# Transformer block with retention, gated mixing and a convolutional feed-forward layer

A Trainium2 kernel in Tile, and a series of changes to it. Each change is traced through the code, then its result is given.

The kernel runs one block on 512 rows of width 1024, as four row tiles of 128 partitions. Weight blocks stream through `raw` tiles, all but the first piece of block 0 on the sync queue, and Scalar and Vector split them into high and low F32R parts, in `w4` tiles or, for six resident blocks, in `blk` tiles; a product of such parts is three matmuls (high by high, high by low, low by high) accumulated in one of eight PSUM banks. Several stages use seven-product block forms, whose sums and differences Vector and GpSimd prepare. The down projection makes two passes of `DP` trips plus four whole rows of blocks, and a last loop normalises each row tile, adds the `x1` residual and stores to `out`. Tile dependencies and the slots of the tags `blk`, `two`, `tmp`, `raw`, `w4` and `ps` order the engines, with `tc.issue_after` edges placing some instructions behind others on one engine.

## The inputs

The reference program's inputs, by name, type and shape:

~~~text
x: float32 [1, 512, 1024]
g_pre_mix: float32 [1024]
w_in: float32 [1024, 7168]
ret_decay_logit: float32 [2, 4]
sgu_ln_g: float32 [1024]
sgu_ln_b: float32 [1024]
w_spatial: float32 [4, 128, 128]
b_spatial: float32 [4, 128]
w_ret_o: float32 [1024, 1024]
w_sgu_o: float32 [1024, 1024]
w_out: float32 [1024, 1024]
g_post_mix: float32 [1024]
g_pre_ffn: float32 [1024]
w_up: float32 [1024, 5632]
conv_w: float32 [3, 5632]
conv_b: float32 [5632]
w_down: float32 [2816, 1024]
g_post_ffn: float32 [1024]
~~~

## The kernel

This version passes the check below. Parts that the changes do not touch are left out, as marked.

~~~python
from contextlib import ExitStack, nullcontext
import numpy as np
import concourse.bass as bass
import concourse.tile as tile
from concourse import mybir
from concourse.masks import make_identity
from concourse._compat import with_exitstack
F32 = mybir.dt.float32
F32R = mybir.dt.float32r
AF = mybir.ActivationFunctionType
ALU = mybir.AluOpType
P = 128
D = 1024
S = 512
NT = S // P
KD = D // P
DFF = 2816
NF = DFF // P
H = 4
DK = 128
DV = 256
EPS = 1e-6
NW = 146
U0, GATE0, GATE1 = 32, 40, 72
LOOK = 4
NBLK = 60
WARM = 18
RES_OUT = 6
DOWN0 = NW - NF
DP = 9
WHOLE = NF - 2 * DP
EAGER = 5
WIDE = 7
ADDED = (0, 2)
UP0 = DOWN0 - 2 * NF
EARLY = 4
COUPLES = [(i, i + 1) for i in range(4, 20, 2)]
PRE, LNG, LNB = 0, 8, 16
CW, CB = 24, 24 + 3 * 2 * NF
DEC = CB + 2 * NF
NPAR = DEC + 8
@with_exitstack
def tile_block(ctx: ExitStack, tc, xT, x, wall, par, cs, wsp, bsp, gpost, gpre, gffn, out):
    nc = tc.nc
    sb = ctx.enter_context(tc.tile_pool(name="sb", bufs=1))
    pp = ctx.enter_context(tc.tile_pool(name="pp", bufs=8, space=bass.MemoryType.PSUM))
    dp_ = ctx.enter_context(tc.tile_pool(name="dp", bufs=1, space=bass.MemoryType.DRAM))
    uid = [0]
    def nm(s):
        uid[0] += 1
        return f"{s}_{uid[0]}"
    def blk(dt=F32, n="blk", shape=(P, S)):
        return sb.tile(list(shape), dt, tag="blk", bufs=NBLK, name=nm(n))
    def two(dt=F32R, n="two"):
        return sb.tile([P, 2 * S], dt, tag="two", bufs=8, name=nm(n))
    def tmp(n="tmp", shape=(P, S)):
        return sb.tile(list(shape), F32, tag="tmp", bufs=6, name=nm(n))
    def halves(n):
        return [blk(n=n), blk(n=n)]
    def small(n, w, bufs=2):
        return sb.tile([P, w], F32, tag=n, bufs=bufs, name=nm(n))
    def ps(shape=(P, S)):
        return pp.tile(list(shape), F32, tag="ps", name=nm("ps"))
    def const(n, shape):
        return sb.tile(list(shape), F32, tag=n, bufs=1, name=n)
    def copy(o, i):
        nc.scalar.activation(out=o, in_=i, func=AF.Copy)
    def as32(t):
        return t.bitcast(F32)
    def split(hi, lo, src):
        copy(hi, src)
        return nc.vector.tensor_sub(lo, src, as32(hi))
    RES1 = NW - 22 - 44
    RES0 = RES1 - RES_OUT
    FORMS = ("B11", "B21", "T1", "T2", "T3", "T4", "B22")
    units = []
    i = 0
    while i < NW:
        pair = [(f, i) for f in FORMS]
        if U0 <= i < GATE0:
            units += pair
            i += 2
        elif GATE0 <= i < GATE1:
            units += pair[:4] + [("blk", i + 2)] + pair[4:] + [("blk", i + 3)]
            i += 4
        elif i == UP0 + 2 * COUPLES[0][0]:
            for a, b in COUPLES:
                pair = [(f, UP0 + 2 * a) for f in FORMS]
                units += pair[:4] + [("blk", UP0 + 2 * b)] + pair[4:] + [("blk", UP0 + 2 * b + 1)]
            i = UP0 + 2 * COUPLES[-1][1] + 2
        elif i == DOWN0:
            for _ in range(2):
                pairs = [[("q", i + j), ("t", i + j)] for j in range(DP)]
                whole = [[("blk", i + DP)], [("blk", i + DP + 1)]]
                for u in pairs[:4] + whole[:1] + pairs[4:6] + whole[1:] + pairs[6:] if i == DOWN0 else pairs + whole:
                    units += u
                i += DP + WHOLE // 2
        else:
            units.append(("blk", i))
            i += 1
    w_ready, w_pos, w_held, w_raw, w_low, w_behind = {}, [0, 0], [0], {}, {}, []
    def raw_tile():
        return sb.tile([P, 1024], F32, tag="raw", bufs=4, name=nm("raw"))
    def slot(n, at=0, w=1024):
        return sb.tile([P, 1088], F32R, tag="w4", bufs=9, name=nm(n))[:, at : at + w]
    def w_block(i):
        raw = raw_tile() if i else raw0
        resident = RES0 <= i < RES1
        if i > 0:
            nc.sync.dma_start(raw, wall[i])
        if resident:
            hi, lo = [], []
            for c in range(2):
                h_, l_ = blk(F32R, "wh"), blk(F32R, "wl")
                split(h_, l_, raw[:, c * S : (c + 1) * S])
                hi.append(h_)
                lo.append(l_)
        else:
            at = 48 if i >= DOWN0 else 16 if UP0 <= i < UP0 + EARLY else 0
            hi, lo = slot("wh", at), slot("wl", at)
            if i == 0:
                pieces = [slice(0, P), slice(P, S), slice(S, 2 * S)]
                for f in pieces:
                    if f.start:
                        nc.sync.dma_start(raw[:, f], wall[i, :, f])
                    (nc.vector.tensor_copy if f.start == 0 else copy)(hi[:, f], raw[:, f])
                for f in pieces:
                    nc.vector.tensor_sub(lo[:, f], raw[:, f], as32(hi[:, f]))
            else:
                split(hi, lo, raw)
        return hi, lo
    def w_form(form, i):
        if form == "B11":
            a, b = raw_tile(), raw_tile()
            nc.sync.dma_start(a, wall[i])
            nc.sync.dma_start(b, wall[i + 1])
            w_raw["B11"], w_raw["B12"] = a[:, :S], a[:, S:]
            w_raw["B22"], w_raw["B21"] = b[:, :S], b[:, S:]
        elif form == "T1":
            t = raw_tile()
            w_raw["T1"], w_raw["T2"], w_raw["T3"], w_raw["T4"] = t[:, :S], t[:, S:], w_raw["B12"], t[:, S:]
            nc.vector.tensor_add(w_raw["T1"], w_raw["B11"], w_raw["B12"])
            nc.vector.tensor_add(w_raw["T3"], w_raw["B12"], w_raw["B22"])
            nc.gpsimd.tensor_tensor(out=w_raw["T2"], in0=w_raw["T1"], in1=w_raw["B22"], op=ALU.add)
        elif form == "T4":
            nc.gpsimd.tensor_tensor(out=w_raw["T4"], in0=w_raw["T2"], in1=w_raw["B21"], op=ALU.add)
        w = slot("wf", 0, 1088)
        head = form in FORMS[:4]
        at = S + 16 if (i == GATE0 if head else i == U0) or U0 < i < GATE0 else S + 48
        hi, lo = w[:, at : at + S], w[:, 16 : S + 16]
        split(hi, lo, w_raw[form])
        return hi, lo
    def w_down(form, i):
        if form == "q":
            raw = w_raw["q"] = raw_tile()
            nc.sync.dma_start(raw, wall[i])
            raw = raw[:, : 3 * 256]
        else:
            b, raw = w_raw["q"], raw_tile()
            two = "p (n c) -> p n c"
            with tc.issue_after(w_behind[0]) if w_behind and i > DOWN0 + DP + WHOLE // 2 + 1 else nullcontext():
                nc.vector.tensor_tensor(
                    out=raw[:, :512].rearrange(two, n=2), in0=b[:, :512].rearrange(two, n=2),
                    in1=b[:, None, 768:].to_broadcast([P, 2, 256]), op=ALU.add,
                )
                nc.vector.tensor_add(raw[:, 512:768], raw[:, :256], b[:, 256:512])
                nc.vector.tensor_add(raw[:, 768:], raw[:, 512:768], b[:, 512:768])
        w = 768 if form == "q" else 1024
        hi, lo = slot("dh", 16 if i == DOWN0 else 48, w), slot("dl", 48, w)
        if w_behind:
            copy(hi, raw)
            with tc.issue_after(w_behind[0]):
                nc.vector.tensor_sub(lo, raw, as32(hi))
        else:
            w_low[form, i] = split(hi, lo, raw).ins
        return hi, lo
    def w_unit(u):
        return w_block(u[1]) if u[0] == "blk" else (w_down if u[0] in "qt" else w_form)(*u)
    def w_size(u):
        return 2 if u[0] in ("blk", "q", "t") else 1
    def w_next():
        u = units[w_pos[1]]
        w_ready[w_pos[1]] = w_unit(u)
        w_pos[1] += 1
        return w_size(u)
    def w_get(look=LOOK, most=99):
        i = w_pos[0]
        w_pos[0] += 1
        room = 2 * look + (2 if w_size(units[i]) == 2 else 0)
        n = sum(w_size(u) for u in units[i : w_pos[1]])
        while w_pos[1] < len(units) and (w_pos[1] <= i or n + w_size(units[w_pos[1]]) <= min(most, max(room, 9 if look == LOOK else 0))):
            n += w_next()
        return w_ready.pop(i)
    def mm3(o, ah, al, bh, bl, start, stop):
        nc.tensor.matmul(o, ah, bh, start=start, stop=False)
        nc.tensor.matmul(o, ah, bl, start=False, stop=False)
        nc.tensor.matmul(o, al, bh, start=False, stop=stop)
    part = const("part", [P, NPAR + 16])[:, :NPAR]
    nc.scalar.dma_start(part, par)
    raw0 = raw_tile()
    nc.scalar.dma_start(raw0[:, 0:P], wall[0, :, 0:P])
    wact = const("wact", [P, 16])
    warm = blk(n="warm", shape=(P, P))
    nc.vector.memset(warm, 0.0)
    w16 = warm.bitcast(mybir.dt.bfloat16)
    copy(wact, warm[:, 0:16])
    def col(i):
        return part[:, i : i + 1]
    xh, xl, xp2, xg = [], [], [], {}
    def load_x(k):
        t = tmp("xT")
        nc.sync.dma_start(t, xT[k])
        if k % 2 == 0:
            xp2.append((two(n="xh"), two(n="xl")))
        h_, l_ = (a[:, k % 2 * S : (k % 2 + 1) * S] for a in xp2[-1])
        nc.scalar.activation(out=h_, in_=t, func=AF.Copy, scale=col(PRE + k))
        xh.append(h_)
        xl.append(l_)
        return t
    def x_low(k, t):
        nc.vector.scalar_tensor_tensor(
            out=xl[k], in0=t, scalar=col(PRE + k), in1=as32(xh[k]), op0=ALU.mult, op1=ALU.subtract
        )
    def x_scaled(k, t):
        xg[k] = blk(n="xg")
        nc.scalar.activation(out=xg[k], in_=t, func=AF.Copy, scale=col(PRE + k))
    hold = raw_tile()
    nc.vector.memset(hold[:, 0:16], 0.0)
    qk = [ps() for _ in range(8)]
    for _ in range(WARM):
        nc.tensor.matmul(qk[7][:, 0 : 2 * P], w16[:, 0:P], w16, start=True, stop=True)
    xts = []
    for k in range(KD):
        xt = load_x(k)
        xts.append(xt)
        if k:
            x_low(k, xt)
        if k == 2:
            copy(hold[:, 0:16], as32(xl[1])[:, 0:16])
        wh, wl = w_get(1 if k < 4 else LOOK)
        if k == 0:
            x_low(k, xt)
            for half in range(2):
                for a, b in ((wh, xh), (wl, xh), (wh, xl)):
                    for m in range(4 * half, 4 * half + 4):
                        nc.tensor.matmul(
                            qk[m], a[:, m * P : (m + 1) * P], b[0], start=a is wh and b is xh, stop=False
                        )
            continue
        if k > 1 and (k - 2) % 4 < 2:
            x_scaled(k - 2, xts[k - 2])
        for m in range(8):
            c = slice(m * P, (m + 1) * P)
            mm3(qk[m], wh[:, c], wl[:, c], xh[k], xl[k], False, k == KD - 1)
    T0, T1 = slice(0, 256), slice(256, 512)
    forms = {n: [] for n in ("S1", "S2", "S3", "S4")}
    def x_forms(k, a=None, b=None, forms=forms):
        a, b = a or xg[k], b or xg[k + 4]
        s_ = blk(n="xs")
        nc.vector.tensor_sub(s_[:, T0], a[:, T1], b[:, T1])
        nc.vector.tensor_sub(s_[:, T1], s_[:, T0], a[:, T0])
        nc.vector.tensor_sub(a[:, T0], a[:, T0], a[:, T1])
        nc.vector.tensor_add(a[:, T1], b[:, T0], s_[:, T1])
        for names, s_ in (("S1", "S2"), s_), (("S3", "S4"), a):
            h_, l_ = blk(F32R, "sh"), blk(F32R, "sl")
            split(h_, l_, s_)
            for n, t in zip(names, (T0, T1)):
                forms[n].append((h_[:, t], l_[:, t]))
    ident = const("ident", [P, P])
    make_identity(nc, ident)
    ones = const("ones", [P, P])
    nc.gpsimd.memset(ones, 1.0)
    wst = blk(n="wst")
    nhalf = const("nhalf", [P, 16])
    nc.gpsimd.memset(nhalf, -0.5)
    def rsqrt(o, v, scale, w):
        t = small("rs", 16, 4)
        nc.gpsimd.tensor_scalar(
            out=t[:, :w], in0=v, scalar1=scale, scalar2=EPS, op0=ALU.mult, op1=ALU.add
        )
        nc.gpsimd.tensor_tensor(out=o, in0=t[:, :w], in1=nhalf[:, :w], op=ALU.pow)
    ss = const("ss", [P, 16])
    for t in range(NT):
        for n in range(2):
            xt = blk(n="x0")
            nc.sync.dma_start(xt, x[t, :, n * S : (n + 1) * S])
            nc.scalar.activation(
                out=xt, in_=xt, func=AF.Square, accum_out=ss[:, 4 * n + t : 4 * n + t + 1]
            )
    nc.vector.tensor_add(ss[:, :NT], ss[:, :NT], ss[:, NT : 2 * NT])
    rstd = const("rstd", [P, NT])
    rsqrt(rstd, ss[:, :NT], 1.0 / D, NT)
# ... lines 293 to 339 left out
    v.tensor_mul(sinr, sinr, rbc)
    def iota(o, pattern, base, mult):
        nc.gpsimd.iota(
            o, pattern=pattern, base=base, channel_multiplier=mult,
            allow_small_or_imprecise_dtypes=True,
        )
    (dp, dn), (xp, xn) = halves("dd"), halves("xx")
    def clip(o, i, op):
        v.tensor_scalar(out=o, in0=i, scalar1=0.0, scalar2=None, op0=op)
# ... lines 349 to 364 left out
    def powers(o, p, n, h):
        v.tensor_scalar(out=o, in0=p, scalar1=lg[:, h : h + 1], scalar2=None, op0=ALU.mult)
        v.scalar_tensor_tensor(
            out=o, in0=n, scalar=lg[:, 4 + h : 5 + h], in1=o, op0=ALU.mult, op1=ALU.add
        )
        nc.scalar.activation(out=o, in_=o, func=AF.Exp)
        return o
    def rotary(m):
        a, b = blk(n="rot"), tmp("rb")
        v.tensor_mul(a, raw[m], cosr)
        v.tensor_mul(b[0:64], raw[m][64:128], sinr[64:128])
        v.tensor_mul(b[64:128], raw[m][0:64], sinr[0:64])
        v.tensor_add(a, a, b)
        return a
    def parts(src, n):
        h_, l_ = blk(F32R, n), blk(F32R, n)
        split(h_, l_, src)
        return h_, l_
    hd = {}
    def prep(h):
        k = rotary(4 + h)
        kp = parts(k, "k")
        q = rotary(h)
        qp = parts(q, "q")
        xi = powers(tmp("xi"), xp, xn, h)
        v.tensor_mul(q, q, xi)
        hd[h] = [qp, kp, parts(q, "qx"), k]
    def k_rows(h):
        k = hd[h][3]
        p = ps()
        for t in range(NT):
            nc.tensor.transpose(p[:, t * P : (t + 1) * P], k[:, t * P : (t + 1) * P], ident)
        kt = tmp("kt")
        v.tensor_mul(
            kt.rearrange("p (t d) -> p t d", t=NT),
            p.rearrange("p (t d) -> p t d", t=NT),
            zt[:, h, :, None].to_broadcast([P, NT, P]),
        )
        hd[h][3] = parts(kt, "kz")
    def t_group():
        acc = [ps() for _ in range(NT)]
        for kp in range(4):
            wh, wl = w_get()
            for t in range(NT):
                c = slice(t * P, (t + 1) * P)
                for kk in range(2):
                    k = 2 * kp + kk
                    f = slice(kk * S, (kk + 1) * S)
                    nc.tensor.matmul(acc[t], xh[k][:, c], wh[:, f], start=k == 0, stop=False)
                    nc.tensor.matmul(acc[t], xh[k][:, c], wl[:, f], start=False, stop=False)
                    nc.tensor.matmul(acc[t], xl[k][:, c], wh[:, f], start=False, stop=k == KD - 1)
            yield acc
    vh, vl = {}, {}
    def v_evac(acc, nh):
        for t in range(NT):
            h_, l_ = blk(F32R, "vh"), blk(F32R, "vl")
            nc.scalar.activation(out=h_, in_=acc[t], func=AF.Copy, scale=rstd[:, t : t + 1])
            v.scalar_tensor_tensor(
                out=l_, in0=acc[t], scalar=rstd[:, t : t + 1], in1=as32(h_),
                op0=ALU.mult, op1=ALU.subtract,
            )
            vh[t, nh], vl[t, nh] = h_, l_
# ... lines 427 to 449 left out
    def states(h):
        nh, e = h // 2, slice((h % 2) * DV, (h % 2 + 1) * DV)
        kh, kl = hd[h][3]
        s = ps()
        for d in range(2):
            for i in range(2):
                t = 2 * d + i
                c = slice(t * P, (t + 1) * P)
                mm3(s[:, d * DV : (d + 1) * DV], kh[:, c], kl[:, c], vh[t, nh][:, e], vl[t, nh][:, e],
                    i == 0, i == 1)
        return parts(s, "st")
    def values(h, sm, st):
# ... lines 462 to 486 left out
        for n in range(NT):
            ot = o_sb[n, nh][:, e]
            v.tensor_scalar(
                out=ot, in0=ot, scalar1=mv[:, n, h, 0:1], scalar2=orstd[:, h, n : n + 1],
                op0=ALU.subtract, op1=ALU.mult,
            )
    svz = {}
# ... lines 494 to 496 left out
    def sv_evac(acc, nh):
        for t in range(NT):
            z = blk(n="sv")
            nc.scalar.activation(
                out=z, in_=acc[t], func=AF.Gelu_apprx_tanh, scale=rstd[:, t : t + 1]
            )
            v.bn_stats(out=sst[:, t, nh, :], in_=z)
            svz[t, nh] = z
        if nh == 1:
            for t in range(NT):
                v.bn_aggr(out=smv[:, t, :], in_=sst[:, t].rearrange("p a b -> p (a b)"))
            rsqrt(srstd, smv[:, :, 1], 1.0, NT)
    def sv_norm():
        for t in range(NT):
            for q in range(2):
                z = svz[t, q]
                v.tensor_scalar(
                    out=z, in0=z, scalar1=smv[:, t, 0:1], scalar2=srstd[:, t : t + 1],
                    op0=ALU.subtract, op1=ALU.mult,
                )
    ogh, ogl = [], []
    def transposed(src, hi, lo):
        for f in range(4):
            p = ps()
            for t in range(NT):
                nc.tensor.transpose(p[:, t * P : (t + 1) * P], src[t][:, f * P : (f + 1) * P], ident)
            h_, l_ = blk(F32R, "gh"), blk(F32R, "gl")
            split(h_, l_, p)
            hi.append(h_)
            lo.append(l_)
    def g_evac(acc, nh):
        for t in range(NT):
            g = tmp("g")
            nc.scalar.activation(out=g, in_=acc[t], func=AF.Silu, scale=rstd[:, t : t + 1])
            v.tensor_mul(o_sb[t, nh], o_sb[t, nh], g)
    def g_turn(nh):
        transposed([o_sb[t, nh] for t in range(NT)], ogh, ogl)
    for h in range(H):
        gen = t_group()
        k_rows(h)
        sm = scores(h)
        acc = next(gen)
        st = states(h)
        next(gen)
        if h + 1 < H:
            prep(h + 1)
        values(h, sm, st)
        for _ in gen:
            pass
        (v_evac, sv_evac, sv_evac, g_evac)[h](acc, (1, 0, 1, 0)[h])
    for n, acc in enumerate(t_group()):
        if n == 0:
            g_turn(0)
        if n < 2:
            for k in (n + 2, n + 6):
                t = tmp("xT")
                nc.gpsimd.dma_start(t, xT[k])
                x_scaled(k, t)
            x_forms(n + 2)
    sv_norm()
    g_evac(acc, 1)
    def f_block(ah, al, n, between=None):
        wh, wl = w_get()
        o = ps()
        for k in range(n):
            if between and k == n // 2:
                between()
            c = slice(k * P, (k + 1) * P)
            mm3(o, wh[:, c], wl[:, c], ah[k], al[k], k == 0, k == n - 1)
        return o
    def x_act(k, t):
        return xh[k][:, t], xl[k][:, t]
    class Pair:
        def __init__(self, func, alloc, act=x_act, forms=forms, scale=None):
            self.func, self.t, self.scale = func, [alloc(), alloc()], scale
            self.act, self.forms = act, forms
            self.b = [ps() for _ in range(3)]
        def product(self, b, act, first, w=None):
            wh, wl = w or w_get()
            o = self.b[b][:, T0]
            for k in range(4):
                c = slice(k * P, (k + 1) * P)
                h_, l_ = act(k)
                for n, (w_, a_) in enumerate(((wh, h_), (wh, l_), (wl, h_))):
                    nc.tensor.matmul(
                        o, w_[:, c], a_, start=first and k == n == 0, stop=k == 3 and n == 2,
                        skip_group_check=True,
                    )
            return o
        def x(self, first, t):
            return lambda k: self.act(first + k, t)
        def s(self, n):
            return lambda k: self.forms[n][k]
        def part1(self):
            c0, c1 = self.t
            o = self.product(0, self.x(0, T0), True)
            copy(c0[:, T0], o)
            o = self.product(1, self.x(4, T0), True)
            v.tensor_add(c0[:, T0], o, c0[:, T0])
            self.product(2, self.s("S1"), True)
            o = self.product(0, self.s("S2"), False)
            copy(c1[:, T0], o)
            if self.scale is not None:
                v.tensor_mul(c0[:, T0], c0[:, T0], self.scale[:, T0])
        def part2(self):
            c0, c1 = self.t
            o = self.product(0, self.s("S3"), False)
            copy(c1[:, T1], o)
            v.tensor_sub(c1[:, T1], self.b[2][:, T0], c1[:, T1])
            self.w = w_get(), w_get()
        def part3(self):
            c0, c1 = self.t
# ... lines 609 to 623 left out
    def row_sums():
        rw = ps()
        nc.tensor.matmul(rw, ones, wst, start=True, stop=True)
        copy(rws, rw)
# ... lines 628 to 640 left out
    def mix(j):
# ... lines 642 to 669 left out
        yl.append(l_)
    def gated_pair(ah, al, late=None):
        p = Pair(AF.Sigmoid, lambda: tmp("sig"), scale=rbc)
        p.part1()
        if late:
            late.part3()
        o = [f_block(ah, al, KD)]
        p.part2()
        o.append(f_block(ah, al, KD, p.part3))
        return zip(o, p.t)
# ... lines 680 to 696 left out
    def bcast(src, n):
        t = halves(n)
        for i in range(2):
            nc.gpsimd.dma_start(t[i], src[None, i * S : (i + 1) * S].to_broadcast([P, S]))
        return t
    class Down:
        def __init__(self, ah, al, nk, res):
            self.a, self.nk, self.res = (ah, al), nk, res
            self.acc = [[ps(), ps()] for _ in range(NT)]
            for k in range(nk - res):
                wh, wl = w_get()
                for t in range(NT):
                    for n in range(2):
                        f = slice(n * S, (n + 1) * S)
                        self.mms(t, k, n, wh[:, f], wl[:, f])
            self.held = [w_get() for _ in range(res)]
        def mms(self, t, k, n, bh, bl):
            c = slice(t * P, (t + 1) * P)
            ah, al = self.a[0][k][:, c], self.a[1][k][:, c]
            o = self.acc[t][n]
            nc.tensor.matmul(o, ah, bh, start=k == 0, stop=False)
            nc.tensor.matmul(o, ah, bl, start=False, stop=False)
            nc.tensor.matmul(o, al, bh, start=False, stop=k == self.nk - 1)
        def finish(self, t, n):
            for i, (wh, wl) in enumerate(self.held):
                self.mms(t, self.nk - self.res + i, n, wh[n], wl[n])
            return self.acc[t][n]
    def mean_square(q, i, p):
        j = tmp("junk")[:, : p.shape[-1]]
        nc.scalar.activation(out=j, in_=p, func=AF.Square, scale=D ** -0.5, accum_out=q[:, i : i + 1])
    def row_scale(q):
        s_, o = small("qs", 1, 4), small("qr", 1, 4)
        i = v.scalar_tensor_tensor(
            out=s_, in0=q[:, 0:1], scalar=EPS, in1=q[:, 1:2], op0=ALU.add, op1=ALU.add
        )
        nc.gpsimd.tensor_tensor(out=o, in0=s_, in1=nhalf[:, 0:1], op=ALU.pow)
        return o, i
# ... lines 734 to 736 left out
    x1 = [[dp_.tile([P, S], F32, tag=f"x1_{t}{n}", name=f"x1_{t}{n}") for n in range(2)] for t in range(NT)]
    def norms(t, acc):
# ... lines 739 to 756 left out
        return xt, q
    def scaled(xt, q):
        sc, _ = row_scale(q)
        zs = []
        for n in range(2):
            z = tmp("xn")
            v.scalar_tensor_tensor(
                out=z, in0=xt[n], scalar=sc, in1=gpf[n], op0=ALU.mult, op1=ALU.mult
            )
            zs.append(z)
        return zs
# ... lines 768 to 784 left out
    def h2(k, t):
        return tuple(h[k // 2][:, k % 2, t] for h in (h2h, h2l))
    h2forms = {n: [None] * 4 for n in ("S1", "S2", "S3", "S4")}
    def h2_parts(n, i, src):
        h_, l_ = blk(F32R, "sh"), blk(F32R, "sl")
        split(h_, l_, src)
        for j in range(2):
            f = slice(j * 256, (j + 1) * 256)
            h2forms[n][2 * i + j] = h_[:, f], l_[:, f]
    def h2_sums(i):
        a0, b0, a1, b1 = h2r[0][i], h2r[0][i + 2], h2r[1][i], h2r[1][i + 2]
        v.tensor_sub(b1, a1, b1)
        v.tensor_sub(a1, a0, a1)
        v.tensor_sub(a0, b1, a0)
        v.tensor_add(b0, b0, a0)
        for n, t in zip(("S1", "S2", "S3", "S4"), (b1, a0, a1, b0)):
            h2_parts(n, i, t)
    def h2_block(w, o, q, between=None):
        wh, wl = w
        for k in range(KD):
            if between and k == KD // 2:
                between()
            c = slice(k * P, (k + 1) * P)
            mm3(o[:, q], wh[:, c], wl[:, c], *h2(k, q), k == 0, k == KD - 1)
    def up_block(between=None):
        (wh, wl), o = w_get(), ps()
        for k in range(KD):
            if between and k == KD // 2:
                between()
            c = slice(k * P, (k + 1) * P)
            mm3(o, wh[:, c], wl[:, c], *h2(k, slice(0, S)), k == 0, k == KD - 1)
        return o
    early_w, early_o = [], []
    def early(e, q, between=None):
        if q == 0:
            early_w.append(w_get(1))
            early_o.append(ps())
        h2_block(early_w[e], early_o[e], (T0, T1)[q], between)
# ... lines 823 to 856 left out
    def gated(ca, cb):
        nc.scalar.activation(out=ca, in_=ca, func=AF.Gelu_apprx_tanh)
        gp.append(blk(n="gp"))
        v.tensor_mul(gp[-1], ca, cb)
    def two_parts(t, wide=False):
        if wide:
            w = two(n="fw")
            h_, l_ = w[:, :S], w[:, S:]
        else:
            h_, l_ = blk(F32R, "fh"), blk(F32R, "fl")
        split(h_, l_, t)
        return h_, l_
    def down_forms(j):
        a, b = gp[2 * j], gp[2 * j + 1]
        first = blk(F32R, "fa")
        split(first[:, T0], first[:, T1], a[:, T0])
        s_ = blk(n="fs")
        v.tensor_sub(s_[:, T0], a[:, T1], b[:, T1])
        v.tensor_sub(s_[:, T1], s_[:, T0], a[:, T0])
        v.tensor_sub(a[:, T0], a[:, T0], a[:, T1])
        v.tensor_add(a[:, T1], b[:, T0], s_[:, T1])
        bh, bl = two_parts(b, j >= WIDE)
        sh, sl = two_parts(s_, j >= WIDE)
        th, tl = two_parts(a, j >= WIDE)
        dforms.append({
            "A11": (first[:, T0], first[:, T1]), "A12": (bh[:, T0], bl[:, T0]), "A22": (bh[:, T1], bl[:, T1]),
            "S1": (sh[:, T0], sl[:, T0]), "S2": (sh[:, T1], sl[:, T1]),
            "S3": (th[:, T0], tl[:, T0]), "S4": (th[:, T1], tl[:, T1]),
        })
    def tile_done(i, o):
        gated(*(conv(t, 2 * i + s_) for s_, t in enumerate(o)))
        if i < COUPLES[-1][1]:
            if i in (7, 11, 13, 17):
                down_forms(len(dforms))
        elif len(dforms) < EAGER:
            down_forms(len(dforms))
    couples = dict(COUPLES)
    i = 0
    while i < NF:
        if i in couples:
            p = Pair(None, lambda: tmp("c"), h2, h2forms)
            p.part1()
            o = [up_block()]
            p.part2()
            o.append(up_block(p.part3))
            tile_done(i, p.t)
            tile_done(i + 1, o)
            i += 2
        else:
            o = []
            for e in (2 * i, 2 * i + 1):
                o.append(early_o[e] if e < EARLY else up_block())
            if i < 2:
                h2_sums(i)
                w_next()
            tile_done(i, o)
            i += 1
    UNITS = (("q", 0, "A11"), ("q", 2, "A12"), ("q", 1, "S4"), ("t", 0, "S1"), ("t", 2, "S2"), ("t", 1, "S3"), ("t", 3, "A22"))
    M1, M2, M3, M5, M6, M7, M4, M8 = range(8)
    whole = []
    def products(m, j, steps={}, one=False):
        for n, (unit, at, act) in enumerate(UNITS):
            if n in (0, 3):
                wh, wl = w_get(most=9 if one and j == DP - 1 else 99)
            if j == 0 and n not in m:
                m[n] = ps()
            f = slice(at * 256, (at + 1) * 256)
            ah, al = dforms[j][act]
            for t in range(2):
                c = slice(t * P, (t + 1) * P)
                o = m[n][:, t * 256 : (t + 1) * 256]
                for i, (a_, w_) in enumerate(((ah, wh), (ah, wl), (al, wh))):
                    nc.tensor.matmul(
                        o, a_[:, c], w_[:, f], start=j == t == i == 0,
                        stop=j == DP - 1 and i == 2 and n not in (M2, M3, M4), skip_group_check=True,
                    )
            steps.get(n, lambda: None)()
    def add_whole(m, t, g, w, last=False, banks=(0, 1)):
        wh, wl = w
        c = slice(t * P, (t + 1) * P)
        for n in banks:
            b = ((M2, M3), (M4, M8))[t // 2][n]
            o = m[b][:, (t % 2) * 256 : (t % 2 + 1) * 256]
            for k in range(2):
                f = slice(k * S + n * 256, k * S + (n + 1) * 256)
                ah, al = whole[2 * g + k]
                for i, (a_, w_) in enumerate(((ah, wh), (ah, wl), (al, wh))):
                    nc.tensor.matmul(
                        o, a_[:, c], w_[:, f], start=b == M8 and t == 2 and g == k == i == 0,
                        stop=last and k == 1 and i == 2, skip_group_check=True,
                    )
    m = {}
    m[M8] = ps()
    later = (("w", 0), ("w", 1), ("f", 5), ("w", 2), ("f", 6), ("w", 3), ("f", 7), ("f", 8))
    c11, c12, c21, c22 = c4 = [blk(n="c") for _ in range(4)]
    e1, e3, uu, yy = tmp("e1"), tmp("e3"), tmp("uu"), tmp("yy")
    def after7():
        v.tensor_add(e1, m[M7], uu)
        v.tensor_sub(yy, m[M5], e1)
        w_behind.append(v.tensor_sub(c12, m[M5], uu).ins)
    def after4(yy=yy):
        v.tensor_add(c21, m1[M4], e0)
        v.tensor_add(c12, c12, e3)
        v.tensor_add(c22, c22, yy)
    steps = {
        M1: lambda: copy(e1, m[M1]),
        M2: lambda: v.tensor_add(c11, m[M2], e1),
        M3: lambda: copy(e3, m[M3]),
        M6: lambda: v.tensor_add(uu, m[M6], e1), M7: after7,
    }
    for j in range(DP):
        products(m, j, steps if j == DP - 1 else {}, True)
        if j + 1 < DP:
            with tc.issue_after(w_low["t", DOWN0 + j + 1]):
                for kind, i in {0: later[:1], 1: later[1:3], 2: later[3:4], 3: later[4:6], 4: later[6:7], 5: later[7:]}.get(j, ()):
                    if kind == "w":
                        whole.append(two_parts(gp[2 * DP + i], i > 1))
                    else:
                        down_forms(i)
        if j in (3, 5):
            w = w_get()
            for t in range(NT):
                add_whole(m, t, j // 2 - 1, w, j == 5)
            if j == 5:
                copy(c22, m[M8])
    gpf = bcast(gffn, "gpf")
    qn = [small("q", 4, 4) for _ in range(NT)]
    zg = []
    def first_share(t):
        zg.append(blk(n="zg"))
        for i in range(2):
            src = c4[2 * (t // 2) + i][:, (t % 2) * 256 : (t % 2 + 1) * 256]
            j = tmp("junk")
            nc.scalar.activation(out=j[:, :256], in_=src, func=AF.Square, scale=D ** -0.5, accum_out=qn[t][:, 2 + i : 3 + i])
            v.tensor_mul(zg[t][:, i * 256 : (i + 1) * 256], src, gpf[0][:, i * 256 : (i + 1) * 256])
        v.tensor_add(qn[t][:, 0:1], qn[t][:, 2:3], qn[t][:, 3:4])
    m1, e0 = m, e1
    m = {n: m[o] for n, o in ((M1, M8), (M2, M1), (M3, M2), (M5, M3), (M6, M6), (M7, M5), (M4, M7), (M8, M4))}
    e1, uu, xx, yy = (blk(n="e") for _ in range(4))
    def after6():
        v.tensor_add(uu, m[M6], e1)
        v.tensor_sub(xx, m[M5], uu)
    def after7():
        v.tensor_add(uu, m[M7], uu)
        v.tensor_sub(yy, m[M5], uu)
    steps = {M1: lambda: copy(e1, m[M1]), M6: after6, M7: after7}
    for j in range(DP):
        products(m, j, steps if j == DP - 1 else {})
        if j == 0:
            w_behind.clear()
            after4()
        if 1 < j < 2 + NT:
            first_share(j - 2)
    ww = [w_get(), w_get()]
    whole_rows = (0, 512), (512, 1024)
    PIECES = [whole_rows, ((0, 256), (256, 512), (512, 1024)), whole_rows, ((0, 512), (512, 768), (768, 1024))]
    def rows(t, sc, z, xt, some=(0, 1, 2)):
        last = t == NT - 1
        for i, (a, b) in enumerate(PIECES[t]):
            if i not in some or a == 0 and t in ADDED:
                continue
            f = slice(a % S, a % S + b - a)
            o = z[a // S][:, f]
            v.scalar_tensor_tensor(
                out=o, in0=o, scalar=sc, in1=xt[a // S][:, f], op0=ALU.mult, op1=ALU.add
            )
            (nc.scalar if last and i == 1 else nc.sync).dma_start(out[t, :, a:b], o)
    xs = {}
    for t in (0, 2, 1, 3):
        if t == NT - 1:
            x3 = raw_tile()
            xs[t] = [x3[:, :S], x3[:, S:]]
        else:
            xs[t] = halves("x1")
        for n in range(1 if t in ADDED else 0, 2):
            nc.sync.dma_start(xs[t][n], x1[t][n])
    wait = None
    for t in (0, 2, 1, 3):
        last = t == NT - 1
        xt = xs[t]
        if last:
            for n in range(2):
                for g in range(2):
                    add_whole(m, t, g, ww[g], g == 1, (n,))
        else:
            for g in range(2):
                add_whole(m, t, g, ww[g], g == 1)
        z, zs_ = blk(n="z"), blk(n="zs")
        for i, (b, e) in enumerate((((M2, e1), (M3, xx)), ((M4, uu), (M8, yy)))[t // 2]):
            f, h = slice((t % 2) * 256, (t % 2 + 1) * 256), slice(i * 256, (i + 1) * 256)
            v.tensor_add(z[:, h], m[b][:, f], e[:, f])
            if last and i == 0:
                mean_square(qn[t], 2, z[:, h])
                v.tensor_mul(zs_[:, h], z[:, h], gpf[1][:, h])
                v.tensor_add(qn[t][:, 0:1], qn[t][:, 0:1], qn[t][:, 2:3])
            elif last:
                v.scalar_tensor_tensor(
                    out=tmp("junk")[:, :256], in0=z[:, h], scalar=1.0 / D, in1=z[:, h],
                    op0=ALU.mult, op1=ALU.mult, accum_out=qn[t][:, 1:2],
                )
        if not last:
            mean_square(qn[t], 1, z)
            v.tensor_mul(zs_, z, gpf[1])
        sc, qs = row_scale(qn[t])
        if t in ADDED:
            o = blk(n="o")
            nc.scalar.activation(out=o, in_=zg[t], func=AF.Copy, scale=sc)
            nc.gpsimd.dma_start(out[t, :, 0:S], o, accum_op=ALU.add)
        with tc.issue_after(qs.ins):
            if last:
                v.tensor_mul(zs_[:, 256:], z[:, 256:], gpf[1][:, 256:])
                rows(*wait, (0,))
            if wait:
                rows(*wait, (1, 2) if last else (0, 1))
        wait = (t, sc, (zg[t], zs_), xt)
    rows(*wait)
def _parts(a, n, w):
    k = a.shape[0] // P
    return a.reshape(k, P, n, w).transpose(2, 1, 0, 3).reshape(n, P, k * w)
def _rows(a):
    return a.reshape(a.shape[0] // P, P, a.shape[1])
def _pairs(a):
    return a.reshape(4, 2, P, S).transpose(0, 2, 1, 3).reshape(4, P, 2 * S)
def _inter(a, b):
    return np.stack([a, b], 1).reshape(2 * a.shape[0], *a.shape[1:])
def _two(a):
    b = _parts(a, 8, P).reshape(4, 2, P, 2, S)
    return np.stack([
        np.concatenate([b[:, 0, :, 0], b[:, 1, :, 0]], -1), np.concatenate([b[:, 1, :, 1], b[:, 0, :, 1]], -1),
    ], 1)
def _up(a):
    for i, _ in COUPLES:
        b, c = a[2 * i].reshape(P, 2, S), a[2 * i + 1].reshape(P, 2, S)
        a[2 * i : 2 * i + 2] = np.stack([
            np.concatenate([b[:, 0], c[:, 0]], -1), np.concatenate([c[:, 1], b[:, 1]], -1),
        ])
    return a
def _gates(a, w):
    return np.concatenate([_two(a), _parts(w, 8, P).reshape(4, 2, P, 1024)], 1).reshape(16, P, 1024)
def _quads(a):
    b = a.reshape(DP, 2, P, 2, 256)
    return np.concatenate([b[:, 0, :, 0], b[:, 1, :, 1], b[:, 1, :, 0], b[:, 0, :, 1]], -1)
def _down(a):
    r = 2 * DP * P
    return np.concatenate([
        p for n in range(2) for c in [a[:, n * S : (n + 1) * S]]
        for p in (_quads(c[:r]), c[r:].reshape(WHOLE // 2, 2, P, S).transpose(0, 2, 1, 3).reshape(-1, P, 1024))
    ])
def _cols(a):
    return np.ascontiguousarray(a.reshape(-1, P).T)
def _rope():
    half = DK // 2
    inv = (1.0 / (np.float32(10000.0) ** (np.arange(half, dtype=np.float32) / np.float32(half)))).astype(np.float32)
    ang = (np.arange(S, dtype=np.float32)[None, :] * inv[:, None]).astype(np.float32).astype(np.float64)
    c, s = np.cos(ang), np.sin(ang)
    return np.stack([np.concatenate([c, c]), np.concatenate([s, -s])]).astype(np.float32)
def kernel(**inputs):
    import concourse.bacc as bacc
    from concourse.bass_utils import run_bass_kernel_spmd
    i = {k: np.asarray(v_) for k, v_ in inputs.items()}
    x = i["x"][0]
# ... lines 1118 to 1153 left out
    args = [
        nc.dram_tensor(n, a.shape, mybir.dt.from_np(a.dtype), kind="ExternalInput").ap()
        for n, a in arrays.items()
    ]
    o = nc.dram_tensor("out", (NT, P, D), F32, kind="ExternalOutput").ap()
# ... lines 1159 to 1163 left out
~~~

## The check

Each version is built for the chip and then run in the instruction-level simulator with its race detector on. The run must end, and the outputs must be finite and agree with the reference within bounds. A version can fail by a data race (a PSUM bank conflict among them), a semaphore race, a deadlock, NaN or inf, wrong values, a read of memory that it has not written, or a refusal by the build. The simulator fills memory that was never written with NaN and refuses most reads of bytes that still belong to an earlier tile. Tile gives a tile its slot at its first write; tiles of one tag take their slots in the order in which the code first writes them, while other ready work may be reordered; a deadlock over slots is found when the kernel is built.

## Change 1, to the kernel above

~~~diff
--- before.py
+++ after.py
@@ -1021,19 +1021,12 @@
                 out=o, in0=o, scalar=sc, in1=xt[a // S][:, f], op0=ALU.mult, op1=ALU.add
             )
             (nc.scalar if last and i == 1 else nc.sync).dma_start(out[t, :, a:b], o)
-    xs = {}
-    for t in (0, 2, 1, 3):
-        if t == NT - 1:
-            x3 = raw_tile()
-            xs[t] = [x3[:, :S], x3[:, S:]]
-        else:
-            xs[t] = halves("x1")
-        for n in range(1 if t in ADDED else 0, 2):
-            nc.sync.dma_start(xs[t][n], x1[t][n])
     wait = None
     for t in (0, 2, 1, 3):
         last = t == NT - 1
-        xt = xs[t]
+        xt = halves("x1")
+        for n in range(1 if t in ADDED else 0, 2):
+            nc.sync.dma_start(xt[n], x1[t][n])
         if last:
             for n in range(2):
                 for g in range(2):
~~~

The change drops the up-front `xs` loads and loads each tile's `x1` halves inside the final loop, with tile 3 now taking `halves("x1")` instead of a `raw_tile()`. Two things are to be checked: whether every `xt` tile can get a `blk` slot in first-write order without waiting on work behind it, and whether no `xt[0]` left unloaded for a tile in `ADDED` is read.

The last loop writes one `x1` half for tiles 0 and 2 and two for tiles 1 and 3, six `blk` tiles. It also writes `z` and `zs_` four times and `o` twice, so it takes sixteen. Beside them one `gpf`, four `zg`, four `e` tiles and four `blk` tiles of `whole` are still read: twenty-nine, against `NBLK = 60`.

The 51 `blk` tiles of `dforms` are last read by `products` in the second `DP` loop, and `c4` by `first_share`. Both stand before the last loop and need none of its loads. `ww = [w_get(), w_get()]` takes the final two units, so no weight load stands behind an `x1` load. Every slot wait points to earlier code, and no circle can close.

For tiles 0 and 2 `range(1 if t in ADDED else 0, 2)` loads only `xt[1]`. `xt` reaches only `rows`, where `a == 0 and t in ADDED` skips piece `(0, 512)`; the remaining piece `(512, 1024)` reads index 1. Tiles 1 and 3 load both halves.

Verdict: it passes the check.

Result: the version passed the check.

## Change 2, to the kernel above

~~~diff
--- before.py
+++ after.py
@@ -32,6 +32,7 @@
 EAGER = 5
 WIDE = 7
 ADDED = (0, 2)
+ENDS = (0, 2, 3, 1)
 UP0 = DOWN0 - 2 * NF
 EARLY = 4
 COUPLES = [(i, i + 1) for i in range(4, 20, 2)]
@@ -914,23 +915,32 @@
     UNITS = (("q", 0, "A11"), ("q", 2, "A12"), ("q", 1, "S4"), ("t", 0, "S1"), ("t", 2, "S2"), ("t", 1, "S3"), ("t", 3, "A22"))
     M1, M2, M3, M5, M6, M7, M4, M8 = range(8)
     whole = []
-    def products(m, j, steps={}, one=False):
-        for n, (unit, at, act) in enumerate(UNITS):
+    def product(m, j, n, w, t):
+        wh, wl = w
+        unit, at, act = UNITS[n]
+        f = slice(at * 256, (at + 1) * 256)
+        ah, al = dforms[j][act]
+        c = slice(t * P, (t + 1) * P)
+        o = m[n][:, t * 256 : (t + 1) * 256]
+        for i, (a_, w_) in enumerate(((ah, wh), (ah, wl), (al, wh))):
+            nc.tensor.matmul(
+                o, a_[:, c], w_[:, f], start=j == t == i == 0,
+                stop=j == DP - 1 and i == 2 and n not in (M2, M3, M4), skip_group_check=True,
+            )
+    def products(m, j, steps={}, one=False, by_tile=False):
+        held = {}
+        for n in range(len(UNITS)):
             if n in (0, 3):
-                wh, wl = w_get(most=9 if one and j == DP - 1 else 99)
+                w = w_get(most=9 if one and j == DP - 1 else 99)
             if j == 0 and n not in m:
                 m[n] = ps()
-            f = slice(at * 256, (at + 1) * 256)
-            ah, al = dforms[j][act]
+            if by_tile and n in (M2, M3, M4):
+                held[n] = w
+                continue
             for t in range(2):
-                c = slice(t * P, (t + 1) * P)
-                o = m[n][:, t * 256 : (t + 1) * 256]
-                for i, (a_, w_) in enumerate(((ah, wh), (ah, wl), (al, wh))):
-                    nc.tensor.matmul(
-                        o, a_[:, c], w_[:, f], start=j == t == i == 0,
-                        stop=j == DP - 1 and i == 2 and n not in (M2, M3, M4), skip_group_check=True,
-                    )
+                product(m, j, n, w, t)
             steps.get(n, lambda: None)()
+        return held
     def add_whole(m, t, g, w, last=False, banks=(0, 1)):
         wh, wl = w
         c = slice(t * P, (t + 1) * P)
@@ -1001,7 +1011,7 @@
         v.tensor_sub(yy, m[M5], uu)
     steps = {M1: lambda: copy(e1, m[M1]), M6: after6, M7: after7}
     for j in range(DP):
-        products(m, j, steps if j == DP - 1 else {})
+        held = products(m, j, steps if j == DP - 1 else {}, by_tile=j == DP - 1)
         if j == 0:
             w_behind.clear()
             after4()
@@ -1009,21 +1019,22 @@
             first_share(j - 2)
     ww = [w_get(), w_get()]
     whole_rows = (0, 512), (512, 1024)
-    PIECES = [whole_rows, ((0, 256), (256, 512), (512, 1024)), whole_rows, ((0, 512), (512, 768), (768, 1024))]
+    PIECES = [whole_rows, ((0, 512), (512, 768), (768, 1024)), whole_rows, ((0, 512), (512, 768), (768, 1024))]
     def rows(t, sc, z, xt, some=(0, 1, 2)):
-        last = t == NT - 1
+        last = t == ENDS[-1]
         for i, (a, b) in enumerate(PIECES[t]):
             if i not in some or a == 0 and t in ADDED:
                 continue
             f = slice(a % S, a % S + b - a)
             o = z[a // S][:, f]
-            v.scalar_tensor_tensor(
+            end = v.scalar_tensor_tensor(
                 out=o, in0=o, scalar=sc, in1=xt[a // S][:, f], op0=ALU.mult, op1=ALU.add
             )
-            (nc.scalar if last and i == 1 else nc.sync).dma_start(out[t, :, a:b], o)
+            nc.sync.dma_start(out[t, :, a:b], o)
+        return end.ins
     xs = {}
-    for t in (0, 2, 1, 3):
-        if t == NT - 1:
+    for t in ENDS:
+        if t == ENDS[-1]:
             x3 = raw_tile()
             xs[t] = [x3[:, :S], x3[:, S:]]
         else:
@@ -1031,30 +1042,32 @@
         for n in range(1 if t in ADDED else 0, 2):
             nc.sync.dma_start(xs[t][n], x1[t][n])
     wait = None
-    for t in (0, 2, 1, 3):
-        last = t == NT - 1
+    for t in ENDS:
+        last = t == ENDS[-1]
         xt = xs[t]
+        for n in (M2, M3) if t < 2 else (M4,):
+            product(m, DP - 1, n, held[n], t % 2)
+        for n in range(2):
+            for g in range(2):
+                add_whole(m, t, g, ww[g], g == 1, (n,))
         if last:
-            for n in range(2):
-                for g in range(2):
-                    add_whole(m, t, g, ww[g], g == 1, (n,))
-        else:
-            for g in range(2):
-                add_whole(m, t, g, ww[g], g == 1)
+            nc.tensor.matmul(m[M6], ident, gpf[1], start=True, stop=True)
+            for n, w in enumerate((S, 256)):
+                nc.tensor.matmul((m[M7], m[M5])[n][:, :w], ident, xt[n][:, :w], start=True, stop=True)
         z, zs_ = blk(n="z"), blk(n="zs")
         for i, (b, e) in enumerate((((M2, e1), (M3, xx)), ((M4, uu), (M8, yy)))[t // 2]):
             f, h = slice((t % 2) * 256, (t % 2 + 1) * 256), slice(i * 256, (i + 1) * 256)
-            v.tensor_add(z[:, h], m[b][:, f], e[:, f])
-            if last and i == 0:
-                mean_square(qn[t], 2, z[:, h])
-                v.tensor_mul(zs_[:, h], z[:, h], gpf[1][:, h])
+            with tc.issue_after(v_last) if i else nullcontext():
+                v_last = v.tensor_add(z[:, h], m[b][:, f], e[:, f]).ins
+            if last:
+                mean_square(qn[t], 2 - i, z[:, h])
+            if last or i == 0 and wait:
+                with tc.issue_after(v_last):
+                    v_last = rows(*wait, (0, 1, 2)[2 * i : 2 * i + 2])
+        if last:
+            with tc.issue_after(v_last):
                 v.tensor_add(qn[t][:, 0:1], qn[t][:, 0:1], qn[t][:, 2:3])
-            elif last:
-                v.scalar_tensor_tensor(
-                    out=tmp("junk")[:, :256], in0=z[:, h], scalar=1.0 / D, in1=z[:, h],
-                    op0=ALU.mult, op1=ALU.mult, accum_out=qn[t][:, 1:2],
-                )
-        if not last:
+        else:
             mean_square(qn[t], 1, z)
             v.tensor_mul(zs_, z, gpf[1])
         sc, qs = row_scale(qn[t])
@@ -1062,14 +1075,12 @@
             o = blk(n="o")
             nc.scalar.activation(out=o, in_=zg[t], func=AF.Copy, scale=sc)
             nc.gpsimd.dma_start(out[t, :, 0:S], o, accum_op=ALU.add)
-        with tc.issue_after(qs.ins):
-            if last:
-                v.tensor_mul(zs_[:, 256:], z[:, 256:], gpf[1][:, 256:])
-                rows(*wait, (0,))
-            if wait:
-                rows(*wait, (1, 2) if last else (0, 1))
+        if last:
+            with tc.issue_after(qs.ins):
+                v.tensor_mul(zs_, z, m[M6])
         wait = (t, sc, (zg[t], zs_), xt)
-    rows(*wait)
+    rows(*wait[:3], (m[M7], m[M5]), (0, 1))
+    rows(*wait, (2,))
 def _parts(a, n, w):
     k = a.shape[0] // P
     return a.reshape(k, P, n, w).transpose(2, 1, 0, 3).reshape(n, P, k * w)
~~~

The change ends on tile 1, defers the last M2, M3 and M4 products to each tile, and copies `gpf[1]` and part of `xt` into PSUM through `ident`. Two things are to be checked: whether `m[M5]`, `m[M6]` and `m[M7]` are overwritten only after their last reads, and whether the weights in `held` and `ww` fit together in the `w4` slots.

In trip 8 of the second loop `by_tile` defers only M2, M3 and M4. `after6` reads `m[M6]` and `m[M5]`, `after7` reads `m[M7]` and `m[M5]`, and both are traced inside that trip. The identity matmuls stand in the last pass of `ENDS`, so the tracked dependencies put these writes after those reads. No later product writes the three banks. `rows` then reads `m[M7]` as `xt[0]`, `m[M5]` as the first 256 columns of `xt[1]`, and the SBUF tile for piece `(768, 1024)`.

`held` keeps one "q" unit for M2 and M3 and one "t" unit for M4, four `w4` tiles. `ww` adds two whole blocks, four more. Eight of nine slots are used, and no unit follows.

Each deferred product runs once per tile half: M2 and M3 at tiles 0 and 1, M4 at tiles 2 and 3. Tile 2 comes before tile 3, so M8's only `start` precedes both halves. Tile 3's `rows` get `(0, 1)` at `i == 0` and `(2,)` at `i == 1`.

Verdict: it passes the check.

Result: the version passed the check.

## Change 3, on top of change 2

~~~diff
--- before.py
+++ after.py
@@ -1019,7 +1019,7 @@
             first_share(j - 2)
     ww = [w_get(), w_get()]
     whole_rows = (0, 512), (512, 1024)
-    PIECES = [whole_rows, ((0, 512), (512, 768), (768, 1024)), whole_rows, ((0, 512), (512, 768), (768, 1024))]
+    PIECES = [whole_rows, ((512, 1024), (256, 512)), whole_rows, ((0, 512), (512, 768), (768, 1024))]
     def rows(t, sc, z, xt, some=(0, 1, 2)):
         last = t == ENDS[-1]
         for i, (a, b) in enumerate(PIECES[t]):
@@ -1052,8 +1052,8 @@
                 add_whole(m, t, g, ww[g], g == 1, (n,))
         if last:
             nc.tensor.matmul(m[M6], ident, gpf[1], start=True, stop=True)
-            for n, w in enumerate((S, 256)):
-                nc.tensor.matmul((m[M7], m[M5])[n][:, :w], ident, xt[n][:, :w], start=True, stop=True)
+            for o, x_ in ((m[M7], xt[1]), (m[M5][:, T1], xt[0][:, T1])):
+                nc.tensor.matmul(o, ident, x_, start=True, stop=True)
         z, zs_ = blk(n="z"), blk(n="zs")
         for i, (b, e) in enumerate((((M2, e1), (M3, xx)), ((M4, uu), (M8, yy)))[t // 2]):
             f, h = slice((t % 2) * 256, (t % 2 + 1) * 256), slice(i * 256, (i + 1) * 256)
@@ -1079,8 +1079,11 @@
             with tc.issue_after(qs.ins):
                 v.tensor_mul(zs_, z, m[M6])
         wait = (t, sc, (zg[t], zs_), xt)
-    rows(*wait[:3], (m[M7], m[M5]), (0, 1))
-    rows(*wait, (2,))
+    o = blk(n="o")[:, T0]
+    nc.scalar.activation(out=o, in_=zg[t][:, T0], func=AF.Copy, scale=sc)
+    nc.gpsimd.tensor_tensor(out=o, in0=o, in1=xt[0][:, T0], op=ALU.add)
+    nc.scalar.dma_start(out[t, :, T0], o)
+    rows(*wait[:3], (m[M5], m[M7]))
 def _parts(a, n, w):
     k = a.shape[0] // P
     return a.reshape(k, P, n, w).transpose(2, 1, 0, 3).reshape(n, P, k * w)
~~~

The change finishes the last tile's columns 0 to 256 on Scalar and GpSimd, and the other columns through `rows` with `m[M5]` and `m[M7]`. Two things are to be checked: whether the new `PIECES[1]` and the separate store cover each column of `out[1]` exactly once, and whether each slice `rows` reads from `m[M5]` and `m[M7]` holds the matching `xt` columns.

`PIECES[1]` is now `((512, 1024), (256, 512))`, and the separate store writes `out[t, :, T0]`, columns 0 to 256. After the loop `t` is 1, the end of `ENDS`, and `rows(*wait[:3], (m[M5], m[M7]))` takes both pieces by its default `some`. The three ranges fill 1024 columns and do not overlap. The Scalar copy reads `zg[t][:, T0]`, which neither piece of `rows` overwrites, and GpSimd adds `xt[0][:, T0]` from the SBUF tile `x3`, so it touches no PSUM.

The identity matmuls put all of `xt[1]` into `m[M7]` and `xt[0][:, T1]` into `m[M5][:, T1]`. Piece `(512, 1024)` has `a // S == 1` and `f` from 0 to 512, so it reads `m[M7]` with `zs_`. Piece `(256, 512)` has `a // S == 0` and `f` from 256 to 512, exactly `T1` of `m[M5]`, with `zg`. Columns 0 to 256 of `m[M5]` keep old data that nothing reads. Each of these two Vector instructions has one PSUM input.

Verdict: it passes the check.

Result: the version passed the check.

## Change 4, on top of change 3

~~~diff
--- before.py
+++ after.py
@@ -1061,9 +1061,12 @@
                 v_last = v.tensor_add(z[:, h], m[b][:, f], e[:, f]).ins
             if last:
                 mean_square(qn[t], 2 - i, z[:, h])
-            if last or i == 0 and wait:
+            if i == 0 and wait:
                 with tc.issue_after(v_last):
-                    v_last = rows(*wait, (0, 1, 2)[2 * i : 2 * i + 2])
+                    v_last = rows(*wait, (0,) if last else (0, 1))
+            if last:
+                with tc.issue_after(v_last):
+                    v_last = v.tensor_mul(zs_[:, h], z[:, h], gpf[1][:, h]).ins
         if last:
             with tc.issue_after(v_last):
                 v.tensor_add(qn[t][:, 0:1], qn[t][:, 0:1], qn[t][:, 2:3])
~~~

The change narrows the `rows` call made while the last tile is processed to piece 0, and adds a per-half multiply of `z` by `gpf[1]` into `zs_`. Two things are to be checked: whether `zs_` holds `z` times `gpf[1]` once when the final `rows` reads it, and whether every piece of `PIECES[3]` is still computed and stored to `out`.

For the last tile, `v.tensor_mul(zs_[:, h], z[:, h], gpf[1][:, h])` fills both halves of `zs_`. Later `v.tensor_mul(zs_, z, m[M6])` writes them again from `z`, and `m[M6]` is `gpf[1]` passed through `ident`. The second write reads `z` and not `zs_`, so the factor enters once. This place holds.

`ENDS` is `(0, 2, 3, 1)`, so while tile 1 is the last, `wait` carries tile 3. `PIECES[3]` has three pieces: `(0, 512)`, `(512, 768)` and `(768, 1024)`. The version it starts from called `rows` with `(0, 1)` at `i == 0` and `(2,)` at `i == 1`. The new condition `i == 0 and wait` admits one call, and `(0,) if last` gives it piece 0 alone. `wait` is then replaced by tile 1's tuple, and the closing `rows(*wait[:3], (m[M5], m[M7]))` serves only that tile.

Pieces 1 and 2 of tile 3 are thus neither scaled nor stored. Columns 512 to 1024 of all 128 rows of `out[3]` stay unwritten, and such memory holds NaN.

Verdict: it produces NaN or inf.

Result: the version produced NaN or inf.

~~~text
output 0 (1, 512, 1024): relative error nan (under 2e-2 is asked for); farthest at (0, 384, 512): nan for 0.4927806854248047; 65536 of 524288 elements are not finite
~~~
